# Gated mixer: the eight u-projection blocks moved to the 512-wide split matmul, with the low half added back by ScalarE and VectorE

A Trainium2 kernel in raw Bass, reviewed for correctness before it was run.

## The reference

~~~python
import math
import jax, jax.numpy as jnp
from jax import lax
import numpy as np
D_MODEL = 1024
BATCH = 1
SEQ = 256
DEPTH = 1
D_MIX = D_MODEL
ATT_WIDTH = D_MIX // 2
POOL_WIDTH = D_MIX - ATT_WIDTH
HEAD_DIM = 64
N_HEADS = ATT_WIDTH // HEAD_DIM
IDX_HEADS = 4
IDX_DIM = 64
IDX_ROPE_DIM = 32
INDEX_TOPK = 256
POOL_WINDOWS = (2, 4, 8, 16)
N_POOL_GROUPS = len(POOL_WINDOWS)
POOL_CH = POOL_WIDTH // N_POOL_GROUPS
D_FF = 2816
ROPE_THETA = 10000.0
NORM_EPS = 1e-6
Q_BLOCK = 128
IN_SPLITS = (ATT_WIDTH, ATT_WIDTH, ATT_WIDTH, IDX_HEADS * IDX_DIM, IDX_DIM, IDX_HEADS, POOL_WIDTH)
IN_COLS = sum(IN_SPLITS)
def rms_norm(x, g):
    xf = x.astype(jnp.float32)
    y = xf * lax.rsqrt(jnp.mean(xf * xf, axis=-1, keepdims=True) + NORM_EPS)
    return (y * g.astype(jnp.float32)).astype(x.dtype)
def rope(x, pos, rot_dim):
    half = rot_dim // 2
    inv = ROPE_THETA ** (-jnp.arange(half, dtype=jnp.float32) / half)
    ang = pos.astype(jnp.float32)[:, None] * inv[None, :]
    cos = jnp.cos(ang)[:, None, :]
    sin = jnp.sin(ang)[:, None, :]
    xr = x[..., :rot_dim].astype(jnp.float32)
    x1, x2 = xr[..., :half], xr[..., half:]
    rot = jnp.concatenate([x1 * cos - x2 * sin, x2 * cos + x1 * sin], axis=-1).astype(x.dtype)
    return jnp.concatenate([rot, x[..., rot_dim:]], axis=-1)
def swiglu(x, w_gate, w_up, w_down):
    return (jax.nn.silu(x @ w_gate) * (x @ w_up)) @ w_down
def dsa_attention(q, k, v, q_idx, k_idx, w_idx, top_k):
    B, S, H, Dh = q.shape
    nb = S // Q_BLOCK
    key_pos = jnp.arange(S)
    scale = Dh ** -0.5
    def to_blocks(a):
        return a.reshape((B, nb, Q_BLOCK) + a.shape[2:]).swapaxes(0, 1)
    def block(args):
        qb, qib, wb, posb = args
        rel = jax.nn.relu(jnp.einsum('bthd,bsd->bths', qib, k_idx).astype(jnp.float32))
        score = jnp.einsum('bth,bths->bts', wb.astype(jnp.float32), rel)
        causal = key_pos[None, :] <= posb[:, None]
        score = jnp.where(causal[None], score, -jnp.inf)
        _, idx = lax.top_k(score, top_k)
        valid = idx <= posb[None, :, None]
        k_sel = jax.vmap(lambda kk, ii: kk[ii])(k, idx)
        v_sel = jax.vmap(lambda vv, ii: vv[ii])(v, idx)
        logits = jnp.einsum('bthd,btkhd->bhtk', qb, k_sel).astype(jnp.float32) * scale
        logits = jnp.where(valid[:, None], logits, -jnp.inf)
        p = jax.nn.softmax(logits, axis=-1).astype(v.dtype)
        return jnp.einsum('bhtk,btkhd->bthd', p, v_sel)
    pos_blocks = jnp.arange(S).reshape(nb, Q_BLOCK)
    out = lax.map(block, (to_blocks(q), to_blocks(q_idx), to_blocks(w_idx), pos_blocks))
    return out.swapaxes(0, 1).reshape(B, S, H * Dh)
def multiscale_pool(u):
    B, S, _ = u.shape
    uf = u.astype(jnp.float32).reshape(B, S, N_POOL_GROUPS, POOL_CH)
    c = jnp.concatenate([jnp.zeros((B, 1, N_POOL_GROUPS, POOL_CH), jnp.float32),
                         jnp.cumsum(uf, axis=1)], axis=1)
    t = jnp.arange(S)
    outs = []
    for g, w in enumerate(POOL_WINDOWS):
        cg = c[:, :, g]
        c_lo = jnp.concatenate([jnp.zeros((B, w - 1, POOL_CH), jnp.float32), cg[:, :S + 1 - w]], axis=1)
        count = jnp.minimum(t + 1, w).astype(jnp.float32)[None, :, None]
        outs.append((cg[:, 1:] - c_lo) / count - uf[:, :, g])
    return jnp.stack(outs, axis=2).astype(u.dtype)
def first_inputs(seed: int = 0) -> dict:
    key = jax.random.key(seed)
    ks = jax.random.split(key, 20)
    f32 = jnp.float32
    def nrm(k, shape, fan_in):
        return jax.random.normal(k, shape, f32) * fan_in ** -0.5
    def gain(k, shape):
        return 1.0 + 0.02 * jax.random.normal(k, shape, f32)
    L = DEPTH
    return {
        "x": jax.random.normal(ks[0], (BATCH, SEQ, D_MODEL), f32),
        "ffn1_norm": gain(ks[1], (L, D_MODEL)),
        "ffn1_w_gate": nrm(ks[2], (L, D_MODEL, D_FF), D_MODEL),
        "ffn1_w_up": nrm(ks[3], (L, D_MODEL, D_FF), D_MODEL),
        "ffn1_w_down": nrm(ks[4], (L, D_FF, D_MODEL), D_FF),
        "mix_norm": gain(ks[5], (L, D_MODEL)),
        "w_in": nrm(ks[6], (L, D_MODEL, IN_COLS), D_MODEL),
        "q_norm": gain(ks[7], (L, HEAD_DIM)),
        "k_norm": gain(ks[8], (L, HEAD_DIM)),
        "pool_w": nrm(ks[9], (L, N_POOL_GROUPS, POOL_CH, POOL_CH), POOL_CH),
        "pool_scale": 0.5 + 0.05 * jax.random.normal(ks[10], (L, POOL_WIDTH), f32),
        "w_out": nrm(ks[11], (L, D_MIX, D_MODEL), D_MIX),
        "ffn2_norm": gain(ks[12], (L, D_MODEL)),
        "ffn2_w_gate": nrm(ks[13], (L, D_MODEL, D_FF), D_MODEL),
        "ffn2_w_up": nrm(ks[14], (L, D_MODEL, D_FF), D_MODEL),
        "ffn2_w_down": nrm(ks[15], (L, D_FF, D_MODEL), D_FF),
    }
def first_block(x, ffn1_norm, ffn1_w_gate, ffn1_w_up, ffn1_w_down, mix_norm, w_in,
              q_norm, k_norm, pool_w, pool_scale, w_out,
              ffn2_norm, ffn2_w_gate, ffn2_w_up, ffn2_w_down):
    B, S, _ = x.shape
    top_k = min(INDEX_TOPK, S // 4)
    pos = jnp.arange(S)
    split_points = list(np.cumsum(IN_SPLITS)[:-1])
    idx_scale = (IDX_HEADS ** -0.5) * (IDX_DIM ** -0.5)
    for l in range(DEPTH):
        x = x + 0.5 * swiglu(rms_norm(x, ffn1_norm[l]), ffn1_w_gate[l], ffn1_w_up[l], ffn1_w_down[l])
        h = rms_norm(x, mix_norm[l])
        proj = h @ w_in[l]
        q, k, v, qi, ki, wi, u = jnp.split(proj, split_points, axis=-1)
        q = rope(rms_norm(q.reshape(B, S, N_HEADS, HEAD_DIM), q_norm[l]), pos, HEAD_DIM)
        k = rope(rms_norm(k.reshape(B, S, N_HEADS, HEAD_DIM), k_norm[l]), pos, HEAD_DIM)
        v = v.reshape(B, S, N_HEADS, HEAD_DIM)
        qi = rope(qi.reshape(B, S, IDX_HEADS, IDX_DIM), pos, IDX_ROPE_DIM)
        ki = rope(ki.reshape(B, S, 1, IDX_DIM), pos, IDX_ROPE_DIM)[:, :, 0]
        wi = wi * idx_scale
        attn = dsa_attention(q, k, v, qi, ki, wi, top_k)
        pooled = jnp.einsum('bsgc,gcd->bsgd', multiscale_pool(u), pool_w[l])
        pooled = pooled.reshape(B, S, POOL_WIDTH) * pool_scale[l]
        x = x + jnp.concatenate([attn, pooled], axis=-1) @ w_out[l]
        x = x + 0.5 * swiglu(rms_norm(x, ffn2_norm[l]), ffn2_w_gate[l], ffn2_w_up[l], ffn2_w_down[l])
    return x
CHUNK = 128
A_WIDTH = D_MODEL
A_HEADS = 8
A_HEAD_DIM = A_WIDTH // A_HEADS
B_WIDTH = D_MODEL
B_GROUPS = 16
B_GROUP_DIM = B_WIDTH // B_GROUPS
CONV_WIDTH = 3
D_FF_2 = ((8 * D_MODEL // 3 + 127) // 128) * 128
N_IN = 2 * A_WIDTH + 3 * B_WIDTH + 2 * D_MODEL
EPS = 1e-6
def rmsnorm(x, g):
    x32 = x.astype(jnp.float32)
    y = x32 * lax.rsqrt(jnp.mean(x32 * x32, axis=-1, keepdims=True) + EPS)
    return y.astype(x.dtype) * g
def swiglu_2(h, w_in, w_out):
    gate, up = jnp.split(h @ w_in, 2, axis=-1)
    return (jax.nn.silu(gate) * up) @ w_out
def spatial_gating(u, v, norm_g, w_s, b_s):
    bsz, s, _ = v.shape
    v = rmsnorm(v, norm_g)
    v = v.reshape(bsz, s // CHUNK, CHUNK, A_HEADS, A_HEAD_DIM)
    v = jnp.einsum('hqp,bcphd->bcqhd', w_s, v) + b_s.T[None, None, :, :, None]
    return u * v.reshape(bsz, s, A_WIDTH)
def short_conv(t, w):
    s = t.shape[1]
    pad = CONV_WIDTH // 2
    tp = jnp.pad(t, ((0, 0), (pad, CONV_WIDTH - 1 - pad), (0, 0)))
    out = w[0] * tp[:, 0:s]
    for k in range(1, CONV_WIDTH):
        out = out + w[k] * tp[:, k:k + s]
    return out
def hybrid_mixer(h, w_in, sgu_norm, sgu_w, sgu_b, conv_w, w_proj_a, w_proj_b, w_out):
    z = h @ w_in
    za, zb, zg = jnp.split(z, [2 * A_WIDTH, 2 * A_WIDTH + 3 * B_WIDTH], axis=-1)
    u, v = jnp.split(jax.nn.gelu(za), 2, axis=-1)
    y_a = spatial_gating(u, v, sgu_norm, sgu_w, sgu_b) @ w_proj_a
    gate_b, gate_c, xb = jnp.split(zb, 3, axis=-1)
    y_b = (gate_b * short_conv(gate_c * xb, conv_w)) @ w_proj_b
    g_a, g_b = jnp.split(zg, 2, axis=-1)
    merged = jax.nn.sigmoid(g_a) * y_a + jax.nn.sigmoid(g_b) * y_b
    return merged @ w_out
def second_inputs(seed: int = 0) -> dict:
    key = jax.random.key(seed)
    ks = jax.random.split(key, 20)
    f32 = jnp.float32
    def nrm(k, shape, scale):
        return jax.random.normal(k, shape, f32) * scale
    def gain(k, shape):
        return 1.0 + 0.05 * jax.random.normal(k, shape, f32)
    return {
        "x": nrm(ks[0], (BATCH, SEQ, D_MODEL), 1.0),
        "ffn1_norm": gain(ks[1], (DEPTH, D_MODEL)),
        "ffn1_w_in": nrm(ks[2], (DEPTH, D_MODEL, 2 * D_FF_2), D_MODEL ** -0.5),
        "ffn1_w_out": nrm(ks[3], (DEPTH, D_FF_2, D_MODEL), D_FF_2 ** -0.5),
        "mix_norm": gain(ks[4], (DEPTH, D_MODEL)),
        "w_in": nrm(ks[5], (DEPTH, D_MODEL, N_IN), D_MODEL ** -0.5),
        "sgu_norm": gain(ks[6], (DEPTH, A_WIDTH)),
        "sgu_w": nrm(ks[7], (DEPTH, A_HEADS, CHUNK, CHUNK), CHUNK ** -0.5),
        "sgu_b": gain(ks[8], (DEPTH, A_HEADS, CHUNK)),
        "conv_w": nrm(ks[9], (DEPTH, CONV_WIDTH, B_WIDTH), CONV_WIDTH ** -0.5),
        "w_proj_a": nrm(ks[10], (DEPTH, A_WIDTH, D_MODEL), A_WIDTH ** -0.5),
        "w_proj_b": nrm(ks[11], (DEPTH, B_WIDTH, D_MODEL), B_WIDTH ** -0.5),
        "w_out": nrm(ks[12], (DEPTH, D_MODEL, D_MODEL), D_MODEL ** -0.5),
        "ffn2_norm": gain(ks[13], (DEPTH, D_MODEL)),
        "ffn2_w_in": nrm(ks[14], (DEPTH, D_MODEL, 2 * D_FF_2), D_MODEL ** -0.5),
        "ffn2_w_out": nrm(ks[15], (DEPTH, D_FF_2, D_MODEL), D_FF_2 ** -0.5),
        "final_norm": gain(ks[16], (D_MODEL,)),
    }
def second_block(x, ffn1_norm, ffn1_w_in, ffn1_w_out, mix_norm, w_in, sgu_norm, sgu_w,
              sgu_b, conv_w, w_proj_a, w_proj_b, w_out, ffn2_norm, ffn2_w_in,
              ffn2_w_out, final_norm):
    for l in range(DEPTH):
        x = x + 0.5 * swiglu_2(rmsnorm(x, ffn1_norm[l]), ffn1_w_in[l], ffn1_w_out[l])
        x = x + hybrid_mixer(rmsnorm(x, mix_norm[l]), w_in[l], sgu_norm[l], sgu_w[l],
                             sgu_b[l], conv_w[l], w_proj_a[l], w_proj_b[l], w_out[l])
        x = x + 0.5 * swiglu_2(rmsnorm(x, ffn2_norm[l]), ffn2_w_in[l], ffn2_w_out[l])
    return rmsnorm(x, final_norm)
def setup_inputs(seed=0):
    out = dict(first_inputs(seed))
    for name, value in second_inputs(seed + 1).items():
        if name != "x":
            out[name + "_2"] = value
    return out
def reference(
    x, ffn1_norm, ffn1_w_gate, ffn1_w_up, ffn1_w_down, mix_norm, w_in, q_norm, k_norm, pool_w,
    pool_scale, w_out, ffn2_norm, ffn2_w_gate, ffn2_w_up, ffn2_w_down, ffn1_norm_2, ffn1_w_in_2,
    ffn1_w_out_2, mix_norm_2, w_in_2, sgu_norm_2, sgu_w_2, sgu_b_2, conv_w_2, w_proj_a_2,
    w_proj_b_2, w_out_2, ffn2_norm_2, ffn2_w_in_2, ffn2_w_out_2, final_norm_2,
):
    x = first_block(
        x, ffn1_norm, ffn1_w_gate, ffn1_w_up, ffn1_w_down, mix_norm, w_in, q_norm, k_norm,
        pool_w, pool_scale, w_out, ffn2_norm, ffn2_w_gate, ffn2_w_up, ffn2_w_down,
    )
    return second_block(
        x, ffn1_norm_2, ffn1_w_in_2, ffn1_w_out_2, mix_norm_2, w_in_2, sgu_norm_2, sgu_w_2,
        sgu_b_2, conv_w_2, w_proj_a_2, w_proj_b_2, w_out_2, ffn2_norm_2, ffn2_w_in_2,
        ffn2_w_out_2, final_norm_2,
    )
_drawn_inputs = setup_inputs
def setup_inputs(seed=0):
    import zlib
    import numpy as np
    out = dict(_drawn_inputs(seed))
    spreads = {}
    factors = {'ffn1_norm': 2.995,
     'q_norm': 8.0,
     'k_norm': 8.0,
     'ffn2_norm': 6.077,
     'sgu_norm_2': 36.528,
     'sgu_b_2': 33.128,
     'ffn2_norm_2': 29.32,
     'pool_scale': 3.932,
     'ffn1_norm_2': 8.0,
     'mix_norm_2': 4.77}
    for name, (base, spread) in spreads.items():
        noise = np.random.default_rng([zlib.crc32(name.encode()), seed]).standard_normal(out[name].shape)
        drawn = base * np.exp(spread * noise) if base else spread * noise
        out[name] = __import__('jax').numpy.asarray(drawn.astype(out[name].dtype))
    for name, factor in factors.items():
        out[name] = (out[name] * factor).astype(out[name].dtype)
    return out
~~~

## The kernel before

This version passed the check below.

Parts that the change does not touch are left out, as marked.

~~~python
from contextlib import ExitStack
import numpy as np
import concourse.bass as bass
from concourse import mybir
F32 = mybir.dt.float32
F32R = mybir.dt.float32r
BF16 = mybir.dt.bfloat16
ALU = mybir.AluOpType
ACT = mybir.ActivationFunctionType
AX = mybir.AxisListType
P = 128
D = 1024
S = 256
KC = D // P
TT = S // P
FF = 2816
FC = FF // P
HEADS, HD = 8, 64
ATT = HEADS * HD
PAIRS = ATT // P
IH, ID, IROT = 4, 64, 32
TOPK = 64
POOLS = (2, 4, 8, 16)
THETA = 10000.0
EPS = 1e-6
SGU_HEADS = 8
CONV = 3
BW = 1024
HALF = BW // 2
RING = 4
IDX_W = IH * ID + ID + IH
IDX_K = BW // IDX_W
IDX_B = -(-KC // IDX_K)
TOK_K = BW // 512
TOK_B = KC // TOK_K
FFN_B = 3 * FC
UP_B = 2 * FC
LEAD = 6
LOOPED = FC - LEAD
MIX1_B = 4 * TOK_B + IDX_B + KC
CONV_B, GATE_B = 3 * KC, 4 * KC
MIX2_B = 2 * TOK_B + CONV_B + KC + GATE_B + KC
START = np.cumsum([0, FFN_B, MIX1_B, FFN_B, FFN_B, MIX2_B, FFN_B]).tolist()
BLOCKS = START[-1]
# ... lines 45 to 48 left out
X_NEW = np.cumsum([0, KC, 4, KC, KC, KC, KC]).tolist()
COLS = {"ffn1": 0, "mix": 8, "ffn2": 16, "ffn1_2": 24, "mix_2": 32, "ffn2_2": 40, "sgu": 48, "conv": 56, "pool": 80}
NCOLS = 84
COLS_ROOM = 96
PHASE_GAIN = ["ffn1", "mix", "ffn2", "ffn1_2", "mix_2", "ffn2_2"]
C_COS, C_SIN, C_ICOS, C_ISIN, C_ID, C_BAND = 0, 128, 256, 288, 320, 448
NCONST = 448 + 2 * 4 * 256
LEAD_ROOM = 96
HIGH_ROOM = 48
PITCH_ROOM = 64
TOKEN_AT = 16
LOW_ROOM = 16
CONST_ROOM = 2560
UNSEL, NEG, MASKED = -3.0e38, -2.0e38, -1.0e30
def build(nc, stream, x_in, cols_in, rows_in, const_in, sgu_w_in, pool_w_in, gain_in, out):
    ctx = ExitStack()
    with ctx:
        def sb(name, shape, dt=F32):
            return ctx.enter_context(nc.sbuf_tensor(name, shape, dt))
        def sem(name):
            return ctx.enter_context(nc.semaphore(name))
# ... lines 70 to 149 left out
        pair = [ctx.enter_context(nc.psum_tensor(f"pair{i}", [P, 2, 512], F32)) for i in range(4)]
# ... lines 151 to 225 left out
        exp_done = sem("exp_done")
        prob_done = sem("prob_done")
        probT_done = sem("probT_done")
        probT_copied = sem("probT_copied")
        pv_done = sem("pv_done")
        v_gelu = sem("v_gelu")
        v_sq = sem("v_sq")
        v_ms_done = sem("v_ms_done")
        v_root_done = sem("v_root_done")
        v_normed = sem("v_normed")
        spatial_done = sem("spatial_done")
        sg_done = sem("sg_done")
        conv_read = sem("conv_read")
        gc_scaled = sem("gc_scaled")
        conv_mid = sem("conv_mid")
        cx_copied = sem("cx_copied")
        cx_added = sem("cx_added")
        gb_copied = sem("gb_copied")
        gb_added = sem("gb_added")
        gb_scaled = sem("gb_scaled")
        tap_done = sem("tap_done")
        conv_done = sem("conv_done")
        yb_hi_done = sem("yb_hi_done")
        yb_split = sem("yb_split")
        u_scaled = sem("u_scaled")
        u_gelu = sem("u_gelu")
        ya_done = sem("ya_done")
        ya_hi_done = sem("ya_hi_done")
        ya_split = sem("ya_split")
        gates_copied = sem("gates_copied")
        gates_added = sem("gates_added")
        gates_scaled = sem("gates_scaled")
        y_copied = sem("y_copied")
        y_added = sem("y_added")
        sig_done = sem("sig_done")
        branch_done = sem("branch_done")
        merged_done = sem("merged_done")
        dve_step = sem("dve_step")
        gain_loaded = sem("gain_loaded")
        x_T = sem("x_T")
        x_T_copied = sem("x_T_copied")
        half_r_made = sem("half_r_made")
        first_tokens = sem("first_tokens")
        y_tok_made = sem("y_tok_made")
        end_sq = sem("end_sq")
        end_gained = sem("end_gained")
        end_part_done = sem("end_part_done")
        end_ms_done = sem("end_ms_done")
        end_root_done = sem("end_root_done")
# ... lines 275 to 280 left out
        def _(sp):
# ... lines 282 to 289 left out
            with sp.Fori(1, BLOCKS // RING) as i:
                for j in range(RING):
                    sp.wait_ge(w_split, RING * i + (j - RING + 1))
                    sp.dma_start(w_raw[:, j, :],
                                 stream[bass.ds(RING * i + j, 1), :, :].rearrange("a p c -> p (a c)")
                                 ).then_inc(arrived[j], 16)
            for n in range(BLOCKS // RING * RING, BLOCKS):
                sp.wait_ge(w_split, n - RING + 1)
                sp.dma_start(w_raw[:, n % RING, :], stream[n]).then_inc(arrived[n % RING], 16)
            for t in range(TT):
                sp.wait_ge(out_ready, t + 1)
# ... lines 301 to 303 left out
        def _(pool):
# ... lines 305 to 347 left out
            terms_together(0)
            pool.wait_ge(w_split, START[1] + 14)
            terms_together(1)
            add_squares(2)
# ... lines 352 to 358 left out
            def scale_gate_b(m):
                pool.wait_ge(gb_added, m + 1)
                nc.gpsimd.tensor_tensor(gb_s, gb_s, rstd[:], ALU.mult).then_inc(gb_scaled, 1)
            for m in range(KC):
                if m:
                    scale_gate_b(m - 1)
                pool.wait_ge(cx_added, m + 1)
                nc.gpsimd.tensor_tensor(gc_s, gc_s, rstd_sq[:], ALU.mult).then_inc(gc_scaled, 1)
                if m:
# ... lines 368 to 370 left out
            for m in range(KC):
                pool.wait_ge(u_gelu, m + 1)
                pool.wait_ge(sg_done, m + 1)
                nc.gpsimd.tensor_tensor(u_s[:, m, :], u_s[:, m, :], sg[:, m, :], ALU.mult).then_inc(ya_done, 1)
            for m in range(KC):
                pool.wait_ge(mix_hi_done, 4 + PAIRS + m + 1)
# ... lines 377 to 382 left out
        def _(act):
            def split(n, i=0, per=0):
                if n >= BLOCKS:
                    return
                slot = n % RING
                act.wait_ge(arrived[slot], 16 * (n // RING + 1) + 16 * (per // RING) * i)
                if n >= RING:
                    act.wait_ge(w_used, n - RING + 1 + per * i)
                at = high_at(n)
                nc.scalar.activation(w_hi[:, slot, at:at + BW], w_raw[:, slot, :], ACT.Copy).then_inc(w_hi_done, 1)
            def square(p, k):
                nc.scalar.activation(x_sq[:, k, :], x[:, k, :], ACT.Square).then_inc(x_sq_done, 1)
            def input_hi(p, k):
                g = COLS[PHASE_GAIN[p]] + k
                nc.scalar.activation(x_hi[:, k, :], x[:, k, :], ACT.Identity, scale=cols[:, g:g + 1]).then_inc(x_hi_done, 1)
            def first_input():
                for c in range(4):
# ... lines 400 to 402 left out
                    if c == 1:
                        for n in range(2):
                            act.wait_ge(arrived[n], 16)
                            nc.scalar.activation(w_hi[:, n, HALF:BW], w_raw[:, n, HALF:BW], ACT.Copy).then_inc(w_hi_done, 1)
                    if 1 <= c < 3:
                        square(0, 2 * c - 2)
# ... lines 409 to 509 left out
            def attention_mixer(n0, p):
# ... lines 511 to 513 left out
                for b in range(6, 10):
                    split(n0 + b)
                def tokens_out(dst, src, used, done):
                    act.wait_ge(w_used, n0 + used)
                    for t in range(TT):
                        nc.scalar.activation(dst[t], src[t], ACT.Identity, scale=r_col[:, t:t + 1]).then_inc(done, 1)
                def token_squares(a):
                    act.wait_ge(qk_cos, 2 * a + 2)
# ... lines 522 to 528 left out
                for b in range(11, 14):
                    split(n0 + b)
                act.wait_ge(w_used, n0 + 11)
                q_w = IH * ID
                for t in range(TT):
# ... lines 534 to 541 left out
                act.wait_ge(idx_T, 1)
                nc.scalar.activation(qiT[:].rearrange("p c s -> p (c s)"), bank[6][:, :], ACT.Copy).then_inc(idx_T_copied, 1)
                nc.scalar.activation(kiT[:], bank[7][:, 0:S], ACT.Copy).then_inc(idx_T_copied, 1)
                act.wait_ge(qk_ms_done, 1)
                nc.scalar.activation(qk_root[:], qk_ms[:], ACT.Sqrt).then_inc(qk_root_done, 1)
# ... lines 547 to 558 left out
                for g in range(4):
                    act.wait_ge(pool_mean, g // 2 + 1)
                    nc.scalar.activation(pool_in[:, g, :], bank[2 + g // 2][:, (g % 2) * S:(g % 2 + 1) * S],
                                         ACT.Copy).then_inc(pool_mean_copied, 1)
                split(n0 + 20)
                for g in range(4):
# ... lines 565 to 572 left out
                for b in range(4):
                    act.wait_ge(qk_T, b + 1)
                    nc.scalar.activation((qT, kT)[b // 2][:, 2 * (b % 2):2 * (b % 2) + 2, :],
                                         bank[(6, 7, 4, 5)[b]][:].rearrange("p (c s) -> p c s", c=2),
                                         ACT.Copy).then_inc(qk_T_copied, 1)
                def exponents(hd):
                    act.wait_ge(logits_read, 2 * hd + 2)
# ... lines 580 to 586 left out
                def turned_out(hd):
                    act.wait_ge(probT_done, hd + 1)
                    if hd >= 2:
                        act.wait_ge(pv_done, hd // 2)
                    nc.scalar.activation(probT[:, hd % 2, :], bank[6][:, 0:3 * P], ACT.Copy).then_inc(probT_copied, 1)
                def mixed_hi(c):
                    act.wait_ge(pv_done, c + 1)
                    nc.scalar.activation(mix_hi[:, c, :], bank[7][:, 0:S], ACT.Copy).then_inc(mix_hi_done, 1)
                split(n0 + 24)
                exponents(0)
# ... lines 597 to 610 left out
            def gated_mixer(n0, p):
# ... lines 612 to 617 left out
                for g in range(2):
                    act.wait_ge(w_used, n0 + 4 * g + 4)
                    for t in range(TT):
                        nc.scalar.activation(v_tok[:, t, g * 512:(g + 1) * 512], bank[4 + 2 * g + t][:, :],
# ... lines 622 to 628 left out
                def high_gate_b(m):
                    act.wait_ge(w_used, n0 + 8 + 3 * m + 3)
                    nc.scalar.activation(gb_low, bank[4 * (m % 2) + 2][:, S:2 * S], ACT.Copy).then_inc(gb_copied, 1)
                def first_tap(m):
                    act.wait_ge(conv_read, m + 1)
                    nc.scalar.activation(conv_a, conv_in[:, 0:S], ACT.Identity,
                                         scale=cols[:, COLS["conv"] + m:COLS["conv"] + m + 1]).then_inc(tap_done, 1)
                def conv_hi(m):
                    act.wait_ge(conv_done, m + 1)
                    nc.scalar.activation(yb_hi[:, m, :], conv_y, ACT.Copy).then_inc(yb_hi_done, 1)
                for m in range(KC):
                    b = n0 + 8 + 3 * m
                    split(b + 3)
                    if m:
                        high_gate_b(m - 1)
                        first_tap(m - 1)
                    split(b + 4)
                    act.wait_ge(w_used, b + 2)
                    nc.scalar.activation(low_s[:], pair[2 * (m % 2)][:, :, S:2 * S], ACT.Copy).then_inc(cx_copied, 1)
                    if m:
                        conv_hi(m - 1)
                    split(b + 5)
                    if m == 0:
                        act.wait_ge(v_ms_done, 1)
                        nc.scalar.activation(v_ss[:, 2, :], v_ss[:, 1, :], ACT.Sqrt).then_inc(v_root_done, 1)
                split(n0 + 35)
                high_gate_b(KC - 1)
                first_tap(KC - 1)
                split(n0 + 36)
                conv_hi(KC - 1)
                def u_act(m):
                    act.wait_ge(u_scaled, m + 1)
                    nc.scalar.activation(u_s[:, m, :], u_s[:, m, :], ACT.Gelu_apprx_tanh).then_inc(u_gelu, 1)
                def ya_part(m):
                    act.wait_ge(ya_done, m + 1)
                    nc.scalar.activation(ya_hi[:, m, :], u_s[:, m, :], ACT.Copy).then_inc(ya_hi_done, 1)
                for m in range(3):
                    u_act(m)
                    split(n0 + 37 + m)
                u_act(3)
                ya_part(0)
                ya_part(1)
                split(n0 + 40)
                u_act(4)
                ya_part(2)
                ya_part(3)
                split(n0 + 41)
                u_act(5)
                ya_part(4)
                split(n0 + 42)
                u_act(6)
                ya_part(5)
                split(n0 + 43)
                u_act(7)
                ya_part(6)
                ya_part(7)
                for m in range(KC):
                    b = n0 + 40 + 4 * m
                    j = 2 * (m % 2)
                    split(b + 4)
                    act.wait_ge(w_used, b + 2)
                    nc.scalar.activation(low_s[:], pair[j][:, :, S:2 * S], ACT.Copy).then_inc(gates_copied, 1)
                    split(b + 5)
                    act.wait_ge(gates_scaled, m + 1)
                    nc.scalar.activation(sig, gates, ACT.Sigmoid).then_inc(sig_done, 1)
                    split(b + 6)
                    act.wait_ge(w_used, b + 4)
                    nc.scalar.activation(hid_b[:], pair[j + 1][:, :, S:2 * S], ACT.Copy).then_inc(y_copied, 1)
                    split(b + 7)
                    act.wait_ge(merged_done, m + 1)
                    nc.scalar.activation(mix_hi[:, m, :], merged, ACT.Copy).then_inc(mix_hi_done, 1)
                for m in range(KC):
                    if m < KC - 1:
                        split(n0 + 76 + m)
                    act.wait_ge(x_new, X_NEW[p] + m + 1)
                    input_hi(p + 1, m)
                    square(p + 1, m)
# ... lines 706 to 708 left out
            act.wait_ge(filled, 1)
            nc.scalar.activation(spare[:], zeros[:, 0:1], ACT.Copy).then_inc(spare_set, 1)
            for n in range(2):
                act.wait_ge(half_arrived[n], 16)
                nc.scalar.activation(w_hi[:, n, 0:HALF], w_raw[:, n, 0:HALF], ACT.Copy).then_inc(half_hi_done, 1)
            act.wait_ge(cols_loaded, 16)
            first_input()
# ... lines 716 to 723 left out
        def _(dve):
            steps = [0]
            def step(ins):
                steps[0] += 1
                ins.then_inc(dve_step, 1)
                dve.wait_ge(dve_step, steps[0])
            def split(n, i=0, per=0):
                if n >= BLOCKS:
                    return
                slot = n % RING
                dve.wait_ge(w_hi_done, n + 1 + per * i)
                at = high_at(n)
                nc.vector.tensor_tensor(w_lo[:, slot, :], w_raw[:, slot, :], w_hi[:, slot, at:at + BW].bitcast(F32),
                                        ALU.subtract).then_inc(w_split, 1)
            def input_lo(p, k):
                g = COLS[PHASE_GAIN[p]]
                dve.wait_ge(x_hi_done, 8 * p + k + 1)
                nc.vector.scalar_tensor_tensor(x_lo[:, k, :], x[:, k, :], cols[:, g + k:g + k + 1],
                                               x_hi[:, k, :].bitcast(F32), ALU.mult, ALU.subtract).then_inc(x_split, 1)
            def residual(p):
                for c in range(4):
                    if c < 3:
                        dve.wait_ge(acc_done, c + 1)
                    else:
                        dve.wait_ge(w_used, START[p + 1])
                    two = x[:, 2 * c:2 * c + 2, :].rearrange("p a s -> p (a s)")
                    nc.vector.tensor_tensor(two, bank[c][:, :], two, ALU.add).then_inc(x_new, 1)
# ... lines 751 to 764 left out
            def inverse_root(p):
                dve.wait_ge(root_done, p + 1)
                inv_root(ms[:], root[:], newton[:], rstd[:]).then_inc(rstd_done, 1)
                dve.wait_ge(rstd_done, p + 1)
            def rms(p):
# ... lines 770 to 778 left out
            def ffn(e, n0, p):
# ... lines 780 to 784 left out
                def add(f, j, reused=True):
                    if reused:
                        dve.wait_ge(hid_done, FC * e + f)
                    dve.wait_ge(low_copied, FC * e + 1 + f)
                    nc.vector.tensor_tensor(sum_s, pair[j][:, :, 0:S], low_s[:], ALU.add).then_inc(parts_added, 1)
                    dve.wait_ge(parts_added, FC * e + 1 + f)
                    nc.vector.tensor_tensor(gate_s, gate_s, rstd[:], ALU.mult).then_inc(gate_scaled, 1)
                def product(f, slot, reused=True):
                    dve.wait_ge(silu_done, FC * e + 1 + f)
                    if reused:
                        dve.wait_ge(hid_split, FC * e + f - 1)
                    nc.vector.tensor_tensor(hid_b[:, slot, :], silu, up_s, ALU.mult).then_inc(hid_done, 1)
                def step(f, i=0):
                    add(4 * i + (f - 2), f % 4)
# ... lines 799 to 818 left out
                def output(m):
                    if DOWN_ENDS[m]:
                        dve.wait_ge(w_used, n0 + UP_B + DOWN_LAST[m] + 1)
                    else:
                        dve.wait_ge(down_done, (KC - 2) * e + m + 1 - sum(DOWN_ENDS[:m]))
# ... lines 824 to 826 left out
                    dve.wait_ge(down_read, KC * e + m + 1)
                    nc.vector.scalar_tensor_tensor(y_s, y_s, 0.5, rstd[:], ALU.mult, ALU.mult).then_inc(y_scaled, 1)
                    dve.wait_ge(y_scaled, KC * e + m + 1)
                    nc.vector.tensor_tensor(x[:, m, :], x[:, m, :], y_s, ALU.add).then_inc(x_new, 1)
                def token_residual(t, h):
                    if h == 0:
                        dve.wait_ge(w_used, n0 + UP_B + FC // 2)
                    elif t == 0:
                        dve.wait_ge(first_tokens, 1)
                    else:
                        dve.wait_ge(w_used, n0 + FFN_B)
                    half = y_tok[:, t, 512 * h:512 * h + 512]
                    nc.vector.scalar_tensor_tensor(half, bank[4 - 4 * h + 2 * t][:, :], r_col[:, t:t + 1], half, ALU.mult,
# ... lines 840 to 894 left out
            def attention_mixer(n0, p):
# ... lines 896 to 951 left out
                for t in range(TT):
                    q_f, k_f = slice(t * HEADS, (t + 1) * HEADS), slice((TT + t) * HEADS, (TT + t + 1) * HEADS)
                    nc.vector.tensor_scalar(qk_f[:, q_f], qk_r[:, q_f], r_col[:, t:t + 1], -HD ** -0.5, ALU.mult,
                                            ALU.mult).then_inc(qk_factor, 1)
                    nc.vector.tensor_scalar(qk_f[:, k_f], qk_r[:, k_f], r_col[:, t:t + 1], None, ALU.mult).then_inc(qk_factor, 1)
                dve.wait_ge(qk_factor, 2 * TT)
                dve.wait_ge(qk_roped, 4)
# ... lines 959 to 1050 left out
            def gated_mixer(n0, p):
# ... lines 1052 to 1083 left out
                for m in range(KC):
# ... lines 1085 to 1091 left out
                    split(b + 4)
                    if m:
                        conv_output(m - 1)
                    if m == 0:
                        dve.wait_ge(v_sq, 2)
                        nc.vector.tensor_scalar(v_ss[:, 1, :], v_ss[:, 0, :], 1.0 / D, EPS, ALU.mult,
                                                ALU.add).then_inc(v_ms_done, 1)
                    dve.wait_ge(cx_copied, m + 1)
                    if m:
                        dve.wait_ge(conv_read, m)
                    nc.vector.tensor_tensor(tmp[:, 0:2, :], pair[2 * (m % 2)][:, :, 0:S], low_s[:], ALU.add).then_inc(cx_added, 1)
                    split(b + 5)
                    if m == 1:
                        dve.wait_ge(v_root_done, 1)
                        step(inv_root(v_ss[:, 1, :], v_ss[:, 2, :], v_ss[:, 3, :], v_ss[:, 4, :]))
                    if m in (2, 3):
                        t = m - 2
                        nc.vector.tensor_scalar(v_tok[:, t, :], v_tok[:, t, :], v_ss[:, 4, t:t + 1], None,
                                                ALU.mult).then_inc(v_normed, 1)
                conv_input(KC - 1)
                split(n0 + 35)
                other_taps(KC - 1)
                add_gate_b(KC - 1)
                def u_scale(m):
                    dve.wait_ge(w_used, n0 + 32 + m + 1)
                    nc.vector.tensor_tensor(u_s[:, m, :], bank[4 + (m + 3) % 4][:, 0:S], rstd[:], ALU.mult).then_inc(u_scaled, 1)
                def ya_part(m):
                    dve.wait_ge(ya_hi_done, m + 1)
                    nc.vector.tensor_tensor(ya_lo[:, m, :], u_s[:, m, :], ya_hi[:, m, :].bitcast(F32),
                                            ALU.subtract).then_inc(ya_split, 1)
                u_scale(0)
                split(n0 + 36)
                conv_output(KC - 1)
                for m in range(1, 4):
                    u_scale(m)
                    split(n0 + 36 + m)
                dve.wait_ge(spatial_done, 1)
                dve.wait_ge(rows_loaded, 16)
                for m in range(KC):
                    nc.vector.scalar_tensor_tensor(
                        sg[:, m, :].rearrange("p (c q) -> p c q", c=TT),
                        acc(m).rearrange("p (c q) -> p c q", c=TT), cols[:, COLS["sgu"] + m:COLS["sgu"] + m + 1],
                        rows[:, 2 * HD + m * P:2 * HD + (m + 1) * P].unsqueeze(1).to_broadcast([P, TT, P]),
                        ALU.mult, ALU.add).then_inc(sg_done, 1)
                u_scale(4)
                split(n0 + 40)
                ya_part(0)
                ya_part(1)
                u_scale(5)
                split(n0 + 41)
# ... lines 1142 to 1151 left out
                for m in range(KC):
# ... lines 1153 to 1161 left out
                    nc.vector.tensor_tensor(gates.rearrange("p (g s) -> p g s", g=2),
                                            gates.rearrange("p (g s) -> p g s", g=2),
                                            rstd[:].unsqueeze(1).to_broadcast([P, 2, S]), ALU.mult).then_inc(gates_scaled, 1)
                    split(b + 5)
                    split(b + 6)
# ... lines 1167 to 1177 left out
                def output(m):
                    dve.wait_ge(w_used, n0 + 72 + m + 1)
                    nc.vector.tensor_tensor(x[:, m, :], bank[m % 4][:, 0:S], x[:, m, :], ALU.add).then_inc(x_high_added, 1)
                    dve.wait_ge(x_high_added, m + 1)
# ... lines 1182 to 1196 left out
            for n in range(2):
                dve.wait_ge(w_hi_done, n + 1)
                nc.vector.tensor_tensor(w_lo[:, n, HALF:BW], w_raw[:, n, HALF:BW], w_hi[:, n, HALF:BW].bitcast(F32),
                                        ALU.subtract).then_inc(w_split, 1)
            for k in range(4, KC):
                input_lo(0, k)
            split(2)
            ffn(0, START[0], 0)
            attention_mixer(START[1], 1)
            ffn(1, START[2], 2)
            ffn(2, START[3], 3)
            gated_mixer(START[4], 4)
            ffn(3, START[5], 5)
        @block.tensor
        def _(pe):
            def three(dst, a_hi, a_lo, b_hi, b_lo, first, last):
                nc.tensor.matmul(dst, a_hi, b_hi, start=first, stop=False, skip_group_check=True)
                nc.tensor.matmul(dst, a_hi, b_lo, start=False, stop=False, skip_group_check=True)
                return nc.tensor.matmul(dst, a_lo, b_hi, start=False, stop=last, skip_group_check=True)
            def both(dst, a_hi, a_lo, b_hl, first, last):
                nc.tensor.matmul(dst, a_hi, b_hl.rearrange("p a s -> p (a s)"), start=first, stop=False, skip_group_check=True)
                return nc.tensor.matmul(dst[:, 0:S], a_lo, b_hl[:, 0, :], start=False, stop=last, skip_group_check=True)
            def wide_block(n, dst, b_hl, i=0, per=0):
                slot = n % RING
                pe.wait_ge(w_split, n + 1 + per * i)
                for k in range(KC):
                    w = slice(k * P, (k + 1) * P)
                    last = both(dst[:], w_hi[:, slot, w], w_lo[:, slot, w], b_hl[:, k, :, :], k == 0, k == KC - 1)
                last.then_inc(w_used, 1)
            def feature_block(n, dst, b_hi, b_lo, i=0, per=0, p=None, ready=None):
                slot = n % RING
                pe.wait_ge(w_split, n + 1 + per * i)
                for k in range(KC):
                    if p is not None:
                        pe.wait_ge(x_split, 8 * p + k + 1)
                    if ready is not None:
                        pe.wait_ge(ready, k + 1)
                    w = slice(k * P, (k + 1) * P)
                    last = three(dst, w_hi[:, slot, w], w_lo[:, slot, w], b_hi[:, k, :], b_lo[:, k, :], k == 0, k == KC - 1)
                last.then_inc(w_used, 1)
            def token_block(n, b, per_block, width, dst, p=None):
                slot = n % RING
                pe.wait_ge(w_split, n + 1)
                for kk in range(min(per_block, KC - b * per_block)):
                    k = b * per_block + kk
                    if p is not None:
                        pe.wait_ge(x_split, 8 * p + k + 1)
                    for t in range(TT):
                        tok, w = slice(t * P, (t + 1) * P), slice(kk * width, (kk + 1) * width)
                        w_at = slice(high_at(n) + kk * width, high_at(n) + (kk + 1) * width)
                        last = three(dst[t][:, 0:width], x_hi[:, k, tok], x_lo[:, k, tok], w_hi[:, slot, w_at],
                                     w_lo[:, slot, w], k == 0, k == KC - 1)
                last.then_inc(w_used, 1)
            def chunk_block(n, b_hi, b_lo, i=0, per=0, first=False, part=range(KC)):
                slot = n % RING
                pe.wait_ge(w_split, n + 1 + per * i)
                for m in part:
                    w = slice(m * P, (m + 1) * P)
                    last = three(acc(m), w_hi[:, slot, w], w_lo[:, slot, w], b_hi, b_lo, first and m % 2 == 0, False)
                    if m == KC - 1:
                        last.then_inc(w_used, 1)
            def last_chunks(n, b_hi, b_lo):
                pe.wait_ge(w_split, n + 2)
                for m in range(KC):
                    w = slice(m * P, (m + 1) * P)
                    for c in range(2):
                        slot = (n + c) % RING
                        last = three(acc(m), w_hi[:, slot, w], w_lo[:, slot, w], b_hi[:, c, :], b_lo[:, c, :], False, c == 1)
                        if m == KC - 1:
                            last.then_inc(w_used, 1)
                    if m % 2 and m < KC - 1:
                        last.then_inc(acc_done, 1)
# ... lines 1269 to 1277 left out
            def tokens_down(n0):
# ... lines 1279 to 1288 left out
                def chunk(k, h, t):
                    n, w = n0 + UP_B + (FC * h + k) // 2, slice(k % 2 * 512, k % 2 * 512 + 512)
                    w_at = slice(high_at(n) + k % 2 * 512, high_at(n) + k % 2 * 512 + 512)
                    pe.wait_ge(w_split, n + 1)
                    if h == 0 and t == 0:
                        pe.wait_ge(hid_split, 3 * FC + k + 1)
# ... lines 1295 to 1297 left out
                for k in range(FC):
# ... lines 1299 to 1302 left out
                    if k % 2:
                        last.then_inc(w_used, 1)
                pe.wait_ge(x_T_copied, 2 * TT)
                for k in range(FC - 4):
                    for t in range(TT):
                        last = chunk(k, 1, t)
                    if k % 2:
                        last.then_inc(w_used, 1)
                for t in range(TT):
                    for k in range(FC - 4, FC):
                        last = chunk(k, 1, t)
                        if t and k % 2:
                            last.then_inc(w_used, 1)
                    if t == 0:
                        last.then_inc(first_tokens, 1)
            def ffn(e, n0, p):
                if p == 0:
                    pe.wait_ge(half_split, 2)
                for k in range(KC):
                    if k == (KC // 2 if p == 0 else 0):
                        pe.wait_ge(w_split, n0 + 2)
                    pe.wait_ge(x_split, 8 * p + k + 1)
                    w = slice(k * P, (k + 1) * P)
                    for c in range(2):
                        slot = (n0 + c) % RING
                        last = both(bank[4 + c][:, :], w_hi[:, slot, w], w_lo[:, slot, w], x_hl[:, k, :, :], k == 0, k == KC - 1)
                        if k == KC - 1:
                            last.then_inc(w_used, 1)
                wide_block(n0 + 2, bank[6], x_hl)
                wide_block(n0 + 3, bank[7], x_hl)
# ... lines 1333 to 1349 left out
                for m in range(KC):
# ... lines 1351 to 1356 left out
                    for k in range(FC):
                        tile = FC * m + k
                        n, w = n0 + UP_B + tile // KC, slice(tile % KC * P, (tile % KC + 1) * P)
                        if tile % KC == 0:
                            pe.wait_ge(w_split, n + 1)
                        if m == 0:
                            pe.wait_ge(hid_split, FC * e + k + 1)
                        last = both(bank[m % 4][:, :], w_hi[:, n % RING, w], w_lo[:, n % RING, w], hid_hl[:, k, :, :], k == 0,
                                    k == FC - 1)
                        if tile % KC == KC - 1:
                            last.then_inc(w_used, 1)
                        elif k == FC - 1:
                            last.then_inc(down_done, 1)
# ... lines 1370 to 1500 left out
                values_of(3)
                mixed(1, range(2, KC))
                pe.wait_ge(mix_split, 4 + PAIRS)
                last_chunks(n0 + 25, mix_hi[:, 2:4, :], mix_lo[:, 2:4, :])
            def gated_mixer(n0, p):
                for b in range(4):
                    token_block(n0 + b, b, TOK_K, 512, (bank[4], bank[5]), p)
                sum_squares(p)
                for b in range(4):
                    if b == 2:
                        token_scales(p)
                    token_block(n0 + 4 + b, b, TOK_K, 512, (bank[6], bank[7]))
                pe.wait_ge(r_col_done, 2)
                with pe.Fori(0, 2) as i:
                    for j in range(4):
                        if j == 1:
                            pe.wait_ge(v_gelu, 4)
                        for c in range(3):
                            wide_block(n0 + 8 + 3 * j + c, bank[4 * (j % 2) + c], x_hl, i, 12)
                for m in range(4):
                    if m == 1:
                        pe.wait_ge(cx_added, KC)
                    elif m == 3:
                        pe.wait_ge(gb_added, KC)
                    feature_block(n0 + 32 + m, bank[4 + (m + 3) % 4][:, 0:S], x_hi, x_lo)
                pe.wait_ge(v_normed, 2)
                pe.wait_ge(sgu_loaded, 16)
                for m in range(KC):
                    for t in range(TT):
                        last = nc.tensor.matmul(acc(m)[:, t * P:(t + 1) * P], v_tok[:, t, m * P:(m + 1) * P], sgu_w[:, m, :],
                                                start=True, stop=True, skip_group_check=True)
                last.then_inc(spatial_done, 1)
                for m in range(4, KC):
                    pe.wait_ge(u_scaled, m - 3)
                    feature_block(n0 + 32 + m, bank[4 + (m + 3) % 4][:, 0:S], x_hi, x_lo)
                pe.wait_ge(sg_done, KC)
                with pe.Fori(0, 4) as i:
                    for j in range(2):
                        b = n0 + 40 + 4 * j
                        if j == 1:
                            pe.wait_ge(u_scaled, KC)
                        wide_block(b, bank[4 * j], x_hl, i, 8)
                        wide_block(b + 1, bank[4 * j + 1], x_hl, i, 8)
                        pe.wait_ge(ya_split, KC)
                        wide_block(b + 2, bank[4 * j + 2], ya_hl, i, 8)
                        pe.wait_ge(yb_split, KC)
                        wide_block(b + 3, bank[4 * j + 3], yb_hl, i, 8)
                base = 4 + PAIRS
                def out_tiles(m, chunks):
                    n = n0 + 72 + m
                    pe.wait_ge(w_split, n + 1)
                    for k in chunks:
                        if m == 0:
                            pe.wait_ge(mix_split, base + k + 1)
                        w = slice(k * P, (k + 1) * P)
                        last = both(bank[m % 4][:, :], w_hi[:, n % RING, w], w_lo[:, n % RING, w], mix_hl[:, k, :, :], k == 0,
                                    k == KC - 1)
                    if chunks[-1] == KC - 1:
                        last.then_inc(w_used, 1)
                pe.wait_ge(y_added, KC - 1)
                for m in range(3):
                    out_tiles(m, range(KC - 1))
                for m in range(3):
                    out_tiles(m, range(KC - 1, KC))
                for m in range(3, KC):
# ... lines 1566 to 1578 left out
DOWN_LAST = [((m + 1) * FC - 1) // KC for m in range(KC)]
DOWN_ENDS = [((m + 1) * FC) % KC == 0 for m in range(KC)]
STAT = [3, 3, 3, 3, 3, 3]
WARM = 16
# ... lines 1583 to 1625 left out
def kernel(**inputs):
# ... lines 1627 to 1664 left out
    args = [nc.dram_tensor(k, v.shape, F32, kind="ExternalInput").ap() for k, v in arrays.items()]
    args.append(nc.dram_tensor("out", (P, TT, D), F32, kind="ExternalOutput").ap())
# ... lines 1667 to 1671 left out
~~~

## The change

The u projection used `feature_block`, which issues three 256-column matmuls per weight chunk. The change uses `wide_block` instead, so `w_hi` meets the high and low halves of x in one 512-column matmul and only `w_lo` needs a second pass. ScalarE copies the low half of each bank into alternating halves of `low_s`. VectorE adds it to the high half, signals `u_added` so that PE can reuse the bank, and then scales by `rstd`.

~~~diff
--- before.py
+++ after.py
@@ -246,8 +246,10 @@
         tap_done = sem("tap_done")
         conv_done = sem("conv_done")
         yb_hi_done = sem("yb_hi_done")
         yb_split = sem("yb_split")
+        u_low = sem("u_low")
+        u_added = sem("u_added")
         u_scaled = sem("u_scaled")
         u_gelu = sem("u_gelu")
         ya_done = sem("ya_done")
         ya_hi_done = sem("ya_hi_done")
@@ -655,30 +657,43 @@
                 high_gate_b(KC - 1)
                 first_tap(KC - 1)
                 split(n0 + 36)
                 conv_hi(KC - 1)
+                def u_low_part(m):
+                    act.wait_ge(w_used, n0 + 32 + m + 1)
+                    if m == 0:
+                        act.wait_ge(cx_added, KC)
+                    elif m >= 2:
+                        act.wait_ge(u_added, m - 1)
+                    nc.scalar.activation(low_s[:, m % 2, :], bank[4 + (m + 3) % 4][:, S:2 * S], ACT.Copy).then_inc(u_low, 1)
                 def u_act(m):
                     act.wait_ge(u_scaled, m + 1)
                     nc.scalar.activation(u_s[:, m, :], u_s[:, m, :], ACT.Gelu_apprx_tanh).then_inc(u_gelu, 1)
                 def ya_part(m):
                     act.wait_ge(ya_done, m + 1)
                     nc.scalar.activation(ya_hi[:, m, :], u_s[:, m, :], ACT.Copy).then_inc(ya_hi_done, 1)
                 for m in range(3):
+                    u_low_part(m)
                     u_act(m)
                     split(n0 + 37 + m)
+                u_low_part(3)
                 u_act(3)
                 ya_part(0)
                 ya_part(1)
+                u_low_part(4)
                 split(n0 + 40)
                 u_act(4)
                 ya_part(2)
                 ya_part(3)
+                u_low_part(5)
                 split(n0 + 41)
                 u_act(5)
                 ya_part(4)
+                u_low_part(6)
                 split(n0 + 42)
                 u_act(6)
                 ya_part(5)
+                u_low_part(7)
                 split(n0 + 43)
                 u_act(7)
                 ya_part(6)
                 ya_part(7)
@@ -1112,10 +1127,13 @@
                 split(n0 + 35)
                 other_taps(KC - 1)
                 add_gate_b(KC - 1)
                 def u_scale(m):
-                    dve.wait_ge(w_used, n0 + 32 + m + 1)
-                    nc.vector.tensor_tensor(u_s[:, m, :], bank[4 + (m + 3) % 4][:, 0:S], rstd[:], ALU.mult).then_inc(u_scaled, 1)
+                    dve.wait_ge(u_low, m + 1)
+                    nc.vector.tensor_tensor(u_s[:, m, :], bank[4 + (m + 3) % 4][:, 0:S], low_s[:, m % 2, :],
+                                            ALU.add).then_inc(u_added, 1)
+                    dve.wait_ge(u_added, m + 1)
+                    nc.vector.tensor_tensor(u_s[:, m, :], u_s[:, m, :], rstd[:], ALU.mult).then_inc(u_scaled, 1)
                 def ya_part(m):
                     dve.wait_ge(ya_hi_done, m + 1)
                     nc.vector.tensor_tensor(ya_lo[:, m, :], u_s[:, m, :], ya_hi[:, m, :].bitcast(F32),
                                             ALU.subtract).then_inc(ya_split, 1)
@@ -1222,19 +1240,8 @@
                 for k in range(KC):
                     w = slice(k * P, (k + 1) * P)
                     last = both(dst[:], w_hi[:, slot, w], w_lo[:, slot, w], b_hl[:, k, :, :], k == 0, k == KC - 1)
                 last.then_inc(w_used, 1)
-            def feature_block(n, dst, b_hi, b_lo, i=0, per=0, p=None, ready=None):
-                slot = n % RING
-                pe.wait_ge(w_split, n + 1 + per * i)
-                for k in range(KC):
-                    if p is not None:
-                        pe.wait_ge(x_split, 8 * p + k + 1)
-                    if ready is not None:
-                        pe.wait_ge(ready, k + 1)
-                    w = slice(k * P, (k + 1) * P)
-                    last = three(dst, w_hi[:, slot, w], w_lo[:, slot, w], b_hi[:, k, :], b_lo[:, k, :], k == 0, k == KC - 1)
-                last.then_inc(w_used, 1)
             def token_block(n, b, per_block, width, dst, p=None):
                 slot = n % RING
                 pe.wait_ge(w_split, n + 1)
                 for kk in range(min(per_block, KC - b * per_block)):
@@ -1521,25 +1528,25 @@
                     if m == 1:
                         pe.wait_ge(cx_added, KC)
                     elif m == 3:
                         pe.wait_ge(gb_added, KC)
-                    feature_block(n0 + 32 + m, bank[4 + (m + 3) % 4][:, 0:S], x_hi, x_lo)
+                    wide_block(n0 + 32 + m, bank[4 + (m + 3) % 4], x_hl)
                 pe.wait_ge(v_normed, 2)
                 pe.wait_ge(sgu_loaded, 16)
                 for m in range(KC):
                     for t in range(TT):
                         last = nc.tensor.matmul(acc(m)[:, t * P:(t + 1) * P], v_tok[:, t, m * P:(m + 1) * P], sgu_w[:, m, :],
                                                 start=True, stop=True, skip_group_check=True)
                 last.then_inc(spatial_done, 1)
                 for m in range(4, KC):
-                    pe.wait_ge(u_scaled, m - 3)
-                    feature_block(n0 + 32 + m, bank[4 + (m + 3) % 4][:, 0:S], x_hi, x_lo)
+                    pe.wait_ge(u_added, m - 3)
+                    wide_block(n0 + 32 + m, bank[4 + (m + 3) % 4], x_hl)
                 pe.wait_ge(sg_done, KC)
                 with pe.Fori(0, 4) as i:
                     for j in range(2):
                         b = n0 + 40 + 4 * j
                         if j == 1:
-                            pe.wait_ge(u_scaled, KC)
+                            pe.wait_ge(u_added, KC)
                         wide_block(b, bank[4 * j], x_hl, i, 8)
                         wide_block(b + 1, bank[4 * j + 1], x_hl, i, 8)
                         pe.wait_ge(ya_split, KC)
                         wide_block(b + 2, bank[4 * j + 2], ya_hl, i, 8)
~~~

## The check

The check is the build for the chip, then a run in the instruction-level simulator with its race detector on. The run must end, and the outputs must be finite and agree with the reference within bounds. The ways it can end:

A. it passes
B. a data race: two accesses to the same memory (SBUF, PSUM or DRAM) that nothing orders, a PSUM bank conflict among them
C. a semaphore race: a wait that different increments can meet, or an increment or clear that is not ordered with a wait and can change what the wait sees
D. deadlock or hang: instructions wait on each other for ever, whether the build finds the cycle, the simulator stops, or the run times out
E. NaN or inf turns up in an output or on the way
F. wrong values: finite, but they differ from the reference by more than the check allows
G. a read of memory that was never written or still holds another tile's data, or an access out of bounds
H. the build refuses the kernel: no space, an operand or instruction that the hardware rules do not allow, or a check of the builder such as low-precision accumulation
I. the chip stops the program with an error

## The review, before the run

**PSUM banks.** The u blocks use `bank[4 + (m + 3) % 4]`, which is 7, 4, 5, 6, 7, 4, 5, 6, and now fill all 512 columns.
- Bank 7 at m=0 was last read by the v gelu, and PE has waited on `v_gelu` 4.
- Banks 4 and 5 are covered by `cx_added` KC, which follows `cx_copied`. Bank 6 is covered by `gb_added` KC.
- For m=4..7, `u_added` m-3 names the previous user of the same bank. VectorE adds only after `u_low`, so both halves have been read.
- The gates loop waits on `u_added` KC before it uses banks 4 to 7. The spatial matmuls go to `acc(m)`, apparently banks 0 to 3. Safe.

**ScalarE against VectorE on one bank.** `u_scale` waits on `u_low` m+1, which follows ScalarE's read. That read follows `w_used`. The two reads are ordered, and PE reaches VectorE through ScalarE.

**`low_s`.** m=0 waits on `cx_added` KC, which covers both halves. m>=2 waits on `u_added` m-1, which is the add of m-2 on the same half. The later gates copy follows `u_act(7)`, hence `u_scaled` 8. Safe.

**`u_s`.** The in-place scale waits on `u_added` m+1. Gelu waits on `u_scaled`. Safe.

**Semaphores.** `u_low` and `u_added` each have one incrementing engine and eight increments. The mixer runs once, so the counts match.

**Numerics.** Columns 0:S hold w_hi·x_hi + w_lo·x_hi, and S:2S hold w_hi·x_lo. Their sum is the old three-term result.

**Removed helper.** Every visible call of `feature_block` was replaced. A call in an omitted line would be a build error, but the attention blocks shown or counted look like token or chunk blocks.

**Engine order at the start of the u phase.** This deserves the least trust, because `u_scale(0)` used to wait on PE alone (`w_used`) and now waits on ScalarE.

ScalarE's program order is `high_gate_b(KC - 1)`, `first_tap(KC - 1)`, `split(n0 + 36)`, `conv_hi(KC - 1)`, and only then `u_low_part(0)`. `conv_hi(7)` begins with `act.wait_ge(conv_done, m + 1)`, that is `conv_done` >= 8.

VectorE's program order is `other_taps(KC - 1)`, `add_gate_b(KC - 1)`, `u_scale(0)`, `split(n0 + 36)`, `conv_output(KC - 1)`.

The body of `conv_output` is omitted, so the source of `conv_done` has to be inferred. The product conv × gate_b needs `gb_scaled`, which Pool raises after `gb_added`, so it cannot sit in `other_taps`, which precedes `add_gate_b`. In the loop, Pool runs `scale_gate_b(m - 1)` before it waits on `cx_added`, which fits a VectorE `conv_output(m - 1)` placed before the `cx_added` add. Pool's omitted step after the `gc_s` scaling fits the yb low split. `conv_output(7)` therefore most likely raises `conv_done` to 8.

The cycle is then:
- VectorE stops in `u_scale(0)` at `dve.wait_ge(u_low, m + 1)`, needing `u_low` >= 1.
- ScalarE stops in `conv_hi(7)`, with `conv_done` at 7.
- `conv_output(7)` is behind `u_scale(0)` on VectorE, and `u_low_part(0)` is behind `conv_hi(7)` on ScalarE.

No third engine breaks this. PE can finish the four u blocks whose weights are already split (`n0+32`..`n0+35`), but `w_used` does not help either wait. The old code escaped because `u_scale(0)` needed only PE. It would be safe with `u_low_part(0)` before `conv_hi(KC - 1)`, or with `conv_output(KC - 1)` before `u_scale(0)`.

The later trips hold: `u_act(m)` needs `u_scale(m)`, which precedes VectorE's `split(n0 + 36 + m)`, and `u_low(4..7)` need only u blocks and adds already behind them.

A 8%, B 2%, C 1%, D 84%, E 1%, F 1%, G 1%, H 2%, I 0%.

Forecast: D

## The result

The version deadlocked.

~~~text
DeadlockException: Deadlock detected!
simulate(): machine quiescent with 10 timeline(s) still parked — deadlock:
  core 0 I-1841: parked on SemWait { wait: SyncWait { sync_type: semaphore, id: 199, ant_name: Some("conv_done"), wait_mode: sem_ge_imm, wait_value: Some(8), wait_reg: None }, receive_overhead_ns: 8 }
  core 0 I-1843: parked on DeviceAcquire { device: Engine { engine: Activation, component: WAIT_STAGE }, role: OTHER, parts: DeviceParts { mask: 65535, mode: 0 } }
  core 0 I-3795: parked on SemWait { wait: SyncWait { sync_type: semaphore, id: 202, ant_name: Some("u_low"), wait_mode: sem_ge_imm, wait_value: Some(1), wait_reg: None }, receive_overhead_ns: 7 }
  core 0 I-3797: parked on DeviceAcquire { device: Engine { engine: DVE, component: WAIT_STAGE }, role: OTHER, parts: DeviceParts { mask: 65535, mode: 0 } }
  core 0 I-3799: parked on DeviceAcquire { device: Engine { engine: DVE, component: WAIT_STAGE }, role: OTHER, parts: DeviceParts { mask: 65535, mode: 0 } }
  core 0 I-3802: parked on DeviceAcquire { device: Engine { engine: DVE, component: WAIT_STAGE }, role: OTHER, parts: DeviceParts { mask: 65535, mode: 0 } }
  core 0 I-432: parked on SemWait { wait: SyncWait { sync_type: semaphore, id: 200, ant_name: Some("yb_hi_done"), wait_mode: sem_ge_imm, wait_value: Some(8), wait_reg: None }, receive_overhead_ns: 35 }
  core 0 I-434: parked on DeviceAcquire { device: Engine { engine: Pool, component: WAIT_STAGE }, role: OTHER, parts: DeviceParts { mask: 65535, mode: 0 } }
  core 0 I-7827: parked on SemWait { wait: SyncWait { sync_type: semaphore, id: 203, ant_name: Some("u_added"), wait_mode: sem_ge_imm, wait_value: Some(1), wait_reg: None }, receive_overhead_ns: 12 }
  core 0 I-9022: parked on SemWait { wait: SyncWait { sync_type: semaphore, id: 109, ant_name: Some("w_split"), wait_mode: sem_ge_reg, wait_value: None, wait_reg: Some("SP_tmp_75") }, receive_overhead_ns: 0 }
  Core 0: DVE waits for ACT, ACT waits for DVE.
  The program has branches, so an instruction said to be still to come may never run.
  Core 0: DVE is stuck at I-3795 (TensorTensor, kernel.py:1132): u_low (Sem202) is 0 and must be >= 1. ACT I-1844 (Activation, kernel.py:667) would add 1, but comes 2 instructions after I-1841, where ACT is stuck; 7 more instructions would add to it.
  Core 0: ACT is stuck at I-1841 (Activation, kernel.py:640): conv_done (Sem199) is 7 and must be >= 8. DVE I-3803 (TensorTensor, kernel.py:1098) would add 1, but comes 4 instructions after I-3795, where DVE is stuck.
[cut]
~~~

## The repair

A later version passed the same check. Against the failing version:

~~~diff
--- before.py
+++ after.py
@@ -647,38 +647,40 @@
                     split(b + 4)
                     act.wait_ge(w_used, b + 2)
                     nc.scalar.activation(low_s[:], pair[2 * (m % 2)][:, :, S:2 * S], ACT.Copy).then_inc(cx_copied, 1)
                     if m:
                         conv_hi(m - 1)
                     split(b + 5)
                     if m == 0:
                         act.wait_ge(v_ms_done, 1)
                         nc.scalar.activation(v_ss[:, 2, :], v_ss[:, 1, :], ACT.Sqrt).then_inc(v_root_done, 1)
-                split(n0 + 35)
-                high_gate_b(KC - 1)
-                first_tap(KC - 1)
-                split(n0 + 36)
-                conv_hi(KC - 1)
                 def u_low_part(m):
                     act.wait_ge(w_used, n0 + 32 + m + 1)
                     if m == 0:
                         act.wait_ge(cx_added, KC)
                     elif m >= 2:
                         act.wait_ge(u_added, m - 1)
                     nc.scalar.activation(low_s[:, m % 2, :], bank[4 + (m + 3) % 4][:, S:2 * S], ACT.Copy).then_inc(u_low, 1)
+                split(n0 + 35)
+                high_gate_b(KC - 1)
+                first_tap(KC - 1)
+                u_low_part(0)
+                split(n0 + 36)
+                conv_hi(KC - 1)
                 def u_act(m):
                     act.wait_ge(u_scaled, m + 1)
                     nc.scalar.activation(u_s[:, m, :], u_s[:, m, :], ACT.Gelu_apprx_tanh).then_inc(u_gelu, 1)
                 def ya_part(m):
                     act.wait_ge(ya_done, m + 1)
                     nc.scalar.activation(ya_hi[:, m, :], u_s[:, m, :], ACT.Copy).then_inc(ya_hi_done, 1)
                 for m in range(3):
-                    u_low_part(m)
+                    if m:
+                        u_low_part(m)
                     u_act(m)
                     split(n0 + 37 + m)
                 u_low_part(3)
                 u_act(3)
                 ya_part(0)
                 ya_part(1)
                 u_low_part(4)
                 split(n0 + 40)
                 u_act(4)
~~~

## Which parts matter

Each of these was run through the same check:

- only the part of the repair at lines 656 to 660 (from `split(n0 + 35)`) of the failing version: deadlocked, as before
- only the part of the repair at lines 668 to 668 (from `def u_act(m):`) of the failing version: deadlocked, as before
- only the part of the repair at lines 675 to 675 (from `u_low_part(m)`) of the failing version: deadlocked, as before
- the repair without its part at lines 656 to 660 (from `split(n0 + 35)`) of the failing version: deadlocked, as before
- the repair without its part at lines 668 to 668 (from `def u_act(m):`) of the failing version: deadlocked, as before
- the repair without its part at lines 675 to 675 (from `u_low_part(m)`) of the failing version: failed with a data race ("PsumBankConflict: PSUM bank conflict (core 0): DVE READ(pair2) and the earlier PE WRITE(pair2) both use PSUM bank 4, partitions 0-31, and nothing orders them: the earlier instruction is PE instruction #4235 and engine DVE is only synchronized with PE instructions through #4219. Two engines may not access one 2048-byte PSUM bank within the same 32-partition quadrant at the same time, reads included and whether or not their bytes overlap (here partitions 0-127 on PE and 0-127 on DVE): the bank is one single-ported RAM per partition and the hardware does no")

## Why

**The fault.** Two engines each put the wait for the other's next increment ahead of the increment they owe.

ScalarE's code order after the conv loop is `split(n0 + 35)`, `high_gate_b(KC - 1)`, `first_tap(KC - 1)`, `split(n0 + 36)`, `conv_hi(KC - 1)`. The change's `u_low_part(0)` comes only after these, in the first trip of `for m in range(3)`. `conv_hi(7)` begins with `act.wait_ge(conv_done, m + 1)`, which needs 8.

VectorE's code order is `other_taps(KC - 1)`, `add_gate_b(KC - 1)`, `u_scale(0)`, `split(n0 + 36)`, `conv_output(KC - 1)`. The change gave `u_scale(0)` the new first line `dve.wait_ge(u_low, m + 1)`, which needs 1.

The loop calls `conv_output(m - 1)` for m=1..7. That is seven calls, which fits the tool's "conv_done (Sem199) is 7 and must be >= 8". The eighth call stands behind `u_scale(0)`. No `u_low_part` has run at that point, so "u_low (Sem202) is 0 and must be >= 1". The tool places ScalarE's first `u_low` increment (I-1844) 2 instructions after the stuck I-1841. It places VectorE's missing `conv_done` increment (I-3803) 4 instructions after the stuck I-3795.

The other parked engines follow from this. Pool waits for `yb_hi_done` 8, which `conv_hi(7)` would raise. PE waits for `u_added` 1, which is `pe.wait_ge(u_added, m - 3)` at m=4, so its first four u blocks are behind it.

The old `u_scale(0)` waited only on `w_used`, a PE count, so the same program order was harmless.

**The repair.** It calls `u_low_part(0)` between `first_tap(KC - 1)` and `split(n0 + 36)`, ahead of `conv_hi(KC - 1)`. What that call needs is `w_used` n0+33 and `cx_added` 8. The first comes from a PE block. The second comes from VectorE's loop, before `u_scale(0)`. So `u_low` reaches 1, VectorE goes on to `conv_output(7)`, and `conv_hi(7)` is released. This cures the cycle.

**The parts.** The three parts form one move and are all needed.
- The part at 668 inserts the new order. Without the deletion at 656 to 660, the old `conv_hi(7)` still comes before any `u_low_part`, and the run deadlocked.
- With the deletion but without 668, the five calls are gone altogether, and the run deadlocked too.
- The part at 675, `if m:`, stops a second `u_low_part(0)`. Without it the deadlock gives way to a data race. The extra increment takes `u_low` to 2 while only block n0+32 is known to be done. `u_scale(1)` then reads `bank[4]`, into which PE writes block n0+33. The message fits: a `wide_block` issues 16 matmuls, and PE #4235 is 16 past #4219.

Placing the five calls after `def u_low_part` makes the earlier call possible; the `def` itself is unchanged.

**Not settled.** The body of `conv_output` is left out, so the tie of the `conv_done` increment to it rests on where the tool places I-3803 and on the count of seven calls; the tool does not name the function. The part runs marked "deadlocked, as before" do not show which waits stopped them. Putting `conv_output(KC - 1)` before `u_scale(0)` on VectorE should also break the cycle (not run).

## On a chip

It would hang on a chip as well: the Trainium skill's "PSUM — Partial Sum Buffer" gives ScalarE and VectorE strict FIFO queues, so neither increment can overtake the wait in front of it. The skill's "Debugging Trainium Hangs" names an unsatisfiable set of semaphore waits as a cause of hangs, which end in an execute timeout. No chip run is shown.

## The review in hindsight

The review was right in both the letter and the cause. What decided it was noticing that `u_scale(0)` "used to wait on PE alone (`w_used`) and now waits on ScalarE", and then writing out both engines' program order around that wait.

The body of `conv_output` was out of sight. The review placed the `conv_done` increment by reasoning from `gb_scaled`, which cannot be raised before `add_gate_b`, and said that this was inferred. The tool confirms it: the missing increment comes 4 instructions after the stuck VectorE instruction.

Its first proposed cure, `u_low_part(0)` before `conv_hi(KC - 1)`, is what the repair does. Its second, moving `conv_output(KC - 1)` ahead of `u_scale(0)`, is called safe as flatly as the first, yet no run shown tests it. The bank and `low_s` orderings it closed agree with the repaired version, which passes with the same waits.

## What to carry to other kernels

When a step that needed one engine now needs a second, write out the second engine's program order up to the new increment and list every wait in front of it. If any of those waits is met only by something the waiting engine does later, the two engines stop for ever, even though each buffer's own ordering is sound. When the producer is moved earlier, remove the old call in the same edit. In the run without `if m:`, the leftover call raised the counter one step ahead, and the run ended in a PSUM bank conflict.
